# A change to a kernel

A Trainium2 kernel in Tile. Each change is traced through the code before it is run; then its result is given, and at the end why.

## The inputs

From the reference program:

~~~python
D_MODEL = 1024
BATCH = 1
SEQ = 1024
DEPTH = 2
CHUNK = 64
Q_BLOCK = 128
N_MIXERS = 2
N_HEADS = 16
HEAD_DIM = 64
D_ATT = N_HEADS * HEAD_DIM
SSM_GROUP = 16
D_SSM = D_MODEL
N_GROUPS = D_SSM // SSM_GROUP
STATE = 64
_FF_RAW = -(-8 * D_MODEL // 3)
D_FF = -(-_FF_RAW // 256) * 256
N_FOX = (DEPTH + 1) // 2
N_S5 = DEPTH // 2
EPS = 1e-6
DT_MIN = 1e-3
DT_MAX = 1e-1
kernel_name = 'hybrid_fox_s5_sandwich_trunk'
~~~

The reference program's inputs, by name, type and shape:

~~~text
x: float32 [1, 1024, 1024]
fox_w_in: float32 [1, 1024, 4112]
fox_b_f: float32 [1, 16]
fox_q_gain: float32 [1, 64]
fox_k_gain: float32 [1, 64]
fox_w_out: float32 [1, 1024, 1024]
s5_w_in: float32 [1, 1024, 1024]
s5_log_dt: float32 [1, 64]
s5_lam_re: float32 [1, 64, 64]
s5_lam_im: float32 [1, 64, 64]
s5_b_re: float32 [1, 64, 64, 16]
s5_b_im: float32 [1, 64, 64, 16]
s5_c_re: float32 [1, 64, 16, 64]
s5_c_im: float32 [1, 64, 16, 64]
s5_d: float32 [1, 1024]
s5_w_glu: float32 [1, 1024, 1024]
s5_w_out: float32 [1, 1024, 1024]
mix_pre_gain: float32 [2, 1024]
mix_post_gain: float32 [2, 1024]
ffn_pre_gain: float32 [2, 1024]
ffn_post_gain: float32 [2, 1024]
ffn_w_gate: float32 [2, 1024, 2816]
ffn_w_up: float32 [2, 1024, 2816]
ffn_w_down: float32 [2, 2816, 1024]
~~~

## The kernel

This version passes the check below. Parts that the changes do not touch are left out, as marked.

~~~python
import math
from contextlib import ExitStack
import concourse.bass as bass
import concourse.tile as tile
from concourse import mybir
from concourse.masks import make_identity
from concourse._compat import with_exitstack
F32 = mybir.dt.float32
F32R = mybir.dt.float32r
AF = mybir.ActivationFunctionType
ALU = mybir.AluOpType
P = 128
D = 1024
NT = 8
NH = 16
HD = 64
FF = 2816
NF = FF // P
EPS = 1e-6
NEG = -1e30
NPG = 35
LNEXP = 'natural_log_exp_and_others'
MAGIC = 1.5 * 2.0 ** 23
PROJ = (0, 1)
GP = 0
AX = 1.0
PTB = (2,)
PVB = (3,)
def f32(ap):
    return ap.bitcast(F32)
class Rings:
    def __init__(self, tc, pool, n):
        self.pool, self.n, self.uid, self.r = pool, n, 0, {}
    def set(self, **rings):
        for k, v in rings.items():
            self.r[k] = [list(v), 0]
    def __call__(self, ring, shape=(P, D), dt=F32):
        r = self.r[ring]
        pg = r[0][r[1] % len(r[0])]
        r[1] += 1
        self.uid += 1
        return self.pool.tile(list(shape), dt, tag=f"p{pg}", name=f"{ring}_{self.uid}")
def weave(*streams):
    st = [[g, 0.0, max(t, 1e-6)] for g, t in streams]
    while st:
        s = min(st, key=lambda e: e[1] / e[2])
        try:
            s[1] += next(s[0])
        except StopIteration:
            st.remove(s)
def run(g):
    for _ in g:
        pass
def chain(*gs):
    for g in gs:
        yield from g
class Trunk:
    def __init__(self, ctx, tc, A, out):
        self.tc, self.nc, self.A, self.out = tc, tc.nc, A, out
        nc = self.nc
        mk = lambda name, bufs, **k: ctx.enter_context(tc.tile_pool(name=name, bufs=bufs, **k))
        self.cst = mk("cst", 1)
        self.hp = mk("hp", 4)
        self.pp = mk("pp", 1)
        self.sm = mk("sm", 4)
        self.ps = mk("ps", 1, space=bass.MemoryType.PSUM).tile([P, 8 * 512], F32, name="ps")
        self.nS, self.slots = 0, (0, 2)
        self.dr = mk("dr", 1, space=bass.MemoryType.DRAM)
        self.uid = 0
        self.R = Rings(tc, self.pp, NPG)
        self.R.set(raw=[0, 1, 2], wh=[3, 4], wl=[5, 6])
        self.B = {}
        c = self.cst
        self.ident = c.tile([P, P], F32, name="ident")
        make_identity(nc, self.ident)
        self.eps = c.tile([P, 1], F32, name="eps")
        nc.vector.memset(self.eps, EPS)
        self.one = c.tile([P, 1], F32, name="one")
        nc.vector.memset(self.one, 1.0)
        self.lsub, self.proj = nc.vector, PROJ
        self.W, self.loaded, self.cut, self.taken, self.done = [], [], [], 0, {None}
    def nm(self, s):
        self.uid += 1
        return f"{s}{self.uid}"
    def S(self, name, shape=(P, D)):
        self.nS += 1
        return self.bank(self.slots[self.nS % len(self.slots)], 2, shape)
    def bank(self, i, n, shape):
        m = 1
        for x in shape[1:]:
            m *= x
        ps = self.ps[:, i * 512:i * 512 + m]
        if len(shape) == 3:
            ps = ps.rearrange("p (a b) -> p a b", b=shape[2])
        elif len(shape) == 4:
            ps = ps.rearrange("p (a b c) -> p a b c", b=shape[2], c=shape[3])
        return ps
    def pb(self, ring, shape=(P, 512)):
        r = self.B.setdefault(ring, [0])
        bank = ring[r[0] % len(ring)]
        r[0] += 1
        return self.bank(4 + bank, 1, shape)
    def small(self, name, shape=(P, 1)):
        return self.sm.tile(list(shape), F32, tag=name, name=self.nm(name))
    def dram(self, name, shape):
        return self.dr.tile(list(shape), F32, tag=name, name=name)
    def bcast(self, v, n, parts=P):
        return bass.AP(tensor=v.tensor, offset=v.offset, ap=[[0, parts], [1, n]])
    def plan(self, *items):
        self.W += items
    def _load(self, i):
        if i < len(self.W) and i == len(self.loaded) and self.W[i][3] in self.done:
            src, shape = self.W[i][:2]
            raw = self.R("raw", shape)
            self.nc.sync.dma_start(raw, src)
            self.loaded.append(raw)
    def _cut(self, i):
        if i < len(self.W) and i == len(self.cut) and self.W[i][4] in self.done:
            self._load(i)
            src, shape, rings = self.W[i][:3]
            raw = self.loaded[i]
            if callable(rings):
                self.cut.append(rings(raw))
            else:
                h, l = self.R(rings[0], shape, F32R), self.R(rings[1], shape, F32R)
                self.split(h, l, raw)
                self.cut.append((h, l))
            self._load(i + 1)
            self._load(i + 2)
    def split(self, h, l, src):
        self.nc.scalar.copy(h, src)
        self.lsub.tensor_sub(l, src, f32(h))
    def take(self, ahead=1):
        i = self.taken
        self.taken += 1
        for j in range(i, i + 1 + ahead):
            self._cut(j)
        return self.cut[i]
    def cols(self, W, col):
        return (W[:, col:col + P].rearrange("(k p) n -> p k n", p=P), (P, 8, P), ("wh", "wl"), None, None)
    def rows(self, W, row, rings):
        return (W[row:row + P, :], (P, D), rings, None, None)
    def mm3(self, ps, lh, ll, rh, rl, start, stop):
        mm = self.nc.tensor.matmul
        mm(ps, lh, rh, start=start, stop=False)
        mm(ps, lh, rl, start=False, stop=False)
        mm(ps, ll, rh, start=False, stop=stop)
    def fm(self, ps, w, hT, half, step=4):
        wh, wl = w
        h, l = hT[half]
        for k in range(8):
            self.mm3(ps, wh[:, k, :], wl[:, k, :], h[:, k, :], l[:, k, :], k == 0, k == 7)
            if k % step == step - 1:
                yield 0.65 * step
    def new_hT(self):
        return [tuple(self.hp.tile([P, 8, 512], F32R, tag="H", name=self.nm("hT")) for _ in range(2))
                for _ in range(2)]
    def rstd(self, src, junk, cuts=1, out=None):
        nc = self.nc
        V = nc.vector
        ss, n = self.small("ss"), D // cuts
        for i in range(cuts):
            s = slice(i * n, i * n + n)
            part = self.small("sp") if i else ss
            nc.scalar.activation(junk[:, s], src[:, s], AF.Square, accum_out=part)
            if i:
                V.tensor_add(ss, ss, part)
        rt = self.small("rt")
        self.sqrt = nc.scalar.activation(rt, ss, AF.Sqrt, bias=self.eps, scale=1.0 / D)
        v, t, rr = self.small("vv"), self.small("tt"), self.small("rr") if out is None else out
        V.tensor_scalar(v, ss, -0.5 / D, -0.5 * EPS, op0=ALU.mult, op1=ALU.add)
        V.reciprocal(rr, rt)
        V.scalar_tensor_tensor(t, rr, v, rr, op0=ALU.mult, op1=ALU.mult)
        V.scalar_tensor_tensor(rr, t, 1.5, rr, op0=ALU.add, op1=ALU.mult)
        return rr
    def norm(self, src, gain, out, pool=False):
        nc = self.nc
        rr = self.rstd(src, out)
        if pool:
            nc.gpsimd.tensor_mul(out, src, gain)
            self.poolop = nc.gpsimd.tensor_scalar(out, out, rr, 1.0, op0=ALU.mult, op1=ALU.mult)
        else:
            nc.vector.scalar_tensor_tensor(out, src, rr, gain, op0=ALU.mult, op1=ALU.mult)
    def to_fm(self, xn, hl, banks):
        nc = self.nc
        for k0 in (0, 4):
            ps = self.pb(banks, (P, 4, P))
            for k in range(4):
                nc.tensor.transpose(ps[:, k, :], xn[:, (k0 + k) * P:(k0 + k + 1) * P], self.ident)
            h, l = hl(k0)
            nc.scalar.copy(h, ps)
            nc.vector.tensor_sub(l, ps, f32(h))
    def hT_dst(self, hT, tb):
        h, l = hT[tb // 4]
        c = (tb % 4) * P
        return lambda k0: (h[:, k0:k0 + 4, c:c + P], l[:, k0:k0 + 4, c:c + P])
    def gain(self, ring, v):
        g = self.R(ring)
        self.nc.sync.dma_start(g, self.bcast(v, D))
        return g
    def fox_setup(self):
        nc, A, c = self.nc, self.A, self.cst
        self.bones = c.tile([P, P], F32R, name="bones")
# ... lines 204 to 206 left out
        self.cmask = c.tile([P, P], F32, name="cmask")
        nc.gpsimd.memset(self.cmask, 0.0)
        nc.gpsimd.affine_select(out=self.cmask, in_=self.cmask, compare_op=ALU.is_ge, fill=NEG, base=0,
                                pattern=[[-1, P]], channel_multiplier=1)
        self.gcol = []
        for nm_, s in (("fox_q_gain", HD ** -0.5), ("fox_k_gain", 1.0)):
            t = c.tile([P, 1], F32, name=nm_ + "c")
# ... lines 214 to 217 left out
            nc.vector.tensor_scalar_mul(t, t, -0.5 * s)
            self.gcol.append(t)
        self.bf = c.tile([NH, 1], F32, name="bf")
        v = A["fox_b_f"]
# ... lines 222 to 229 left out
    def forget_logits(self, hT):
        nc, R = self.nc, self.R
# ... lines 232 to 234 left out
        for hf in range(2):
            ps = self.pb(self.proj)
            h, l = hT[hf]
            for k in range(8):
# ... lines 239 to 241 left out
                nc.tensor.matmul(ps[0:48], wfs[:, k, 0:48], h[:, k, :], start=(k == 0), stop=(k == 7))
            s = slice(hf * 512, hf * 512 + 512)
            nc.scalar.copy(t1[:, s], ps[32:48])
            nc.vector.scalar_tensor_tensor(z[:, s], ps[0:NH], self.bf, t1[:, s], op0=ALU.add, op1=ALU.add)
            yield 3.4
        self.fgt = z, t1, ones
    def forget_sum(self):
        nc = self.nc
        z, t1, ones = self.fgt
        nc.scalar.activation(t1, z, AF.Abs)
        nc.scalar.activation(t1, t1, AF.Exp, scale=-1.0)
        nc.scalar.activation(t1, t1, AF.Ln, bias=self.one[0:NH])
        nc.vector.tensor_scalar_mul(z, z, -1.0)
        nc.vector.scalar_tensor_tensor(t1, z, 0.0, t1, op0=ALU.max, op1=ALU.add)
        nc.vector.tensor_tensor_scan(z, ones, t1, 0.0, op0=ALU.mult, op1=ALU.add)
        nc.sync.dma_start(self.negc, z)
    def qk_proj(self, w, hT, hf, st):
        nc = self.nc
        if "p" not in st:
            st["p"] = [self.R(f"p{i}", dt=F32R) for i in st["pages"]]
        ps = self.pb(self.proj)
        yield from self.fm(ps, w, hT, hf)
        X, Y = st[hf] = self.R("pt", (P, 2, 512)), self.R("pt", (P, 2, 512), F32R)
        nc.scalar.activation(X[:, 0], ps, AF.Square)
        nc.vector.tensor_copy(X[:, 1], ps)
        nc.scalar.copy(Y[:, 0], X[:, 0])
        nc.vector.tensor_sub(Y[:, 1], X[:, 0], f32(Y[:, 0]))
    def qk_norm(self, which, hf, st):
        nc = self.nc
        X, Y = st[hf]
        p2 = self.pb(self.proj)
# ... lines 273 to 278 left out
        nc.vector.scalar_tensor_tensor(qs, qs, self.gcol[which], r, op0=ALU.mult, op1=ALU.mult)
        nc.vector.scalar_tensor_tensor(t, p2, HD * EPS, t, op0=ALU.add, op1=ALU.mult)
        nc.vector.scalar_tensor_tensor(qs, t, -3.0, qs, op0=ALU.add, op1=ALU.mult)
        s = slice(hf * 512, hf * 512 + 512)
        for i in range(2):
            r, r2 = slice(i * 64, i * 64 + 64), slice(64 - i * 64, 128 - i * 64)
            p = st["p"][i]
            h, h2 = p[r, s], p[r2, s]
# ... lines 287 to 292 left out
    def v_proj(self, w, hT, res, between):
# ... lines 294 to 297 left out
        def tr(hf):
            p2 = self.pb(self.proj, (P, 4, 2, HD))
            for i in range(4):
                tb = hf * 4 + i
                nc.tensor.transpose(p2[:, i].rearrange("p a b -> p (a b)"), vf[:, tb * P:tb * P + P], self.ident)
            nc.scalar.copy(vt[hf][:, :, :, 0:HD], p2)
            nc.vector.tensor_sub(vt[hf][:, :, :, HD:P], p2, f32(vt[hf][:, :, :, 0:HD]))
        for hf in range(2):
# ... lines 306 to 308 left out
            if hf:
                tr(0)
                yield 0.5
            else:
                yield from between
        tr(1)
        yield 0.5
    def qkv(self, hT, res, hp):
        v = []
        q = dict(pages=[9, 11] if hp == 0 else self.qkp[0])
        k = dict(pages=[7, 8, 10] if hp == 0 else self.qkp[1])
        self.qkp = [q["pages"][0], k["pages"][0]], ([12, 13, 14] if hp == 0 else self.qkp[2]), [q["pages"][1]] + k["pages"][1:]
        if hp == 0:
            self.lsub = self.nc.gpsimd
            with self.tc.issue_after(self.poolop.ins):
                wq, wk = self.take(), self.take(0)
            self.lsub = self.nc.vector
# ... lines 326 to 329 left out
            self.proj = (0, 1, 2, 3)
            with self.tc.issue_after(self.sqrt.ins):
                self.nc.scalar.preload_act_table_set(LNEXP)
            self.forget_sum()
# ... lines 334 to 337 left out
            yield from self.qk_norm(0, 1, q)
        else:
            wk = self.take()
            yield from self.qk_proj(wk, hT, 0, k)
# ... lines 342 to 348 left out
            yield from self.qk_norm(0, 0, q)
        last = self.qk_norm(0, 1, q) if hp else self.qk_norm(1, 1, k)
        yield from self.v_proj(wv, hT, v, last)
        res.update(q=q["p"], k=k["p"], v=v)
    def gate(self, hp, o, hT, og_d):
        nc = self.nc
        w = self.take()
        sg = self.R("pt")
        og = self.R("pt" if hp < 7 else "ogk", (P, 8, P))
        for hf in range(2):
            ps = self.pb(self.proj)
            yield from self.fm(ps, w, hT, hf)
            nc.scalar.copy(sg[:, hf * 512:hf * 512 + 512], ps)
        a = nc.scalar.activation(sg, sg, AF.Sigmoid)
        with self.tc.issue_after(a.ins):
            b = nc.scalar.preload_act_table_set(LNEXP)
        nc.vector.tensor_mul(og, o[hp].rearrange("p (a b) -> p b a", b=8), sg.rearrange("p (a b) -> p b a", b=8))
        if hp < 7:
            nc.sync.dma_start(og_d[hp * P:hp * P + P, :], og.rearrange("p a b -> p (a b)"))
        else:
            self.lastk = og
        self.done.add(f"og{hp}" if hp < 7 else "og")
    def attend(self, c, o):
        nc = self.nc
        units = [(h, qb) for h in range(NH) for qb in range(8)]
        An, pt, Pt, pv = {}, {}, {}, {}
        def load_bias(h):
            An[h] = self.R("An")
            nc.sync.dma_start(An[h], self.bcast(self.negc[h:h + 1, :], D))
        def scores(h, qb):
            q, k, kl = c[h // 2]["q"][h % 2], c[h // 2]["k"][h % 2], c[h // 2]["k"][2]
            r = slice(h % 2 * 64, h % 2 * 64 + 64)
            nk = (qb + 1) * P
            qs = slice(qb * P, nk)
            ps = self.S("S")
            for c0 in range(0, nk, 512):
# ... lines 385 to 387 left out
            nc.vector.tensor_add(ps[:, qs], ps[:, qs], self.cmask)
            m, nm = self.small("mx"), self.small("nm")
            nc.vector.tensor_tensor_reduce(out=ps[:, :nk], in0=ps[:, :nk], in1=An[h][:, :nk], op0=ALU.add, op1=ALU.max,
                                           scale=1.0, scalar=-3e38, accum_out=m)
# ... lines 392 to 455 left out
        self.R.set(pt=list(range(25, 29)))
        att = self.attend(c, o)
        held = [next(att)]
        def until(hp):
            while held and held[0][1] <= hp:
                yield held[0][0]
                held.clear()
                for x in att:
                    held.append(x)
                    break
        for hp in range(8):
# ... lines 467 to 475 left out
    def pre_out(self, n):
        self.wo_pre = []
        for _ in range(n):
            self.wo_pre.append(self.take())
            yield 2.0
    def out_proj(self, xload, gpost, gpre, x_d):
        nc, R = self.nc, self.R
        ws = self.wo_pre
        act = self.take()
        while len(ws) < 8:
            ws.append(self.take())
        hT = self.new_hT()
        g1, g2 = self.gain("gn", gpost), self.gain("gn", gpre)
        def after(tb, ps):
            x, y = R("x"), R("y")
            nc.sync.dma_start(x, xload(tb))
            self.norm(ps, g1, y)
            nc.vector.tensor_add(x, x, y)
            nc.sync.dma_start(x_d[:, tb, :], x)
            y = R("y")
            self.norm(x, g2, y)
            return y
        pend = []
        for tb in range(8):
            sh, sl = act if tb == 0 else self.take()
            ps = self.S("pso")
            for k in range(8):
                for c in (slice(0, 512), slice(512, 1024)):
                    self.mm3(ps[:, c], sh[:, k, :], sl[:, k, :], ws[k][0][:, c], ws[k][1][:, c], k == 0, k == 7)
                if k == 3 and pend:
                    t, y = pend.pop(0)
                    self.to_fm(y, self.hT_dst(hT, t), (0, 1, 2, 3))
            pend.append((tb, after(tb, ps)))
        for t, y in pend:
            self.to_fm(y, self.hT_dst(hT, t), (0, 1, 2, 3))
        return hT
    def ffn_plan(self, i, sizes, extra=()):
        A = self.A
        Wg, Wu, Wd = A["ffn_w_gate"][i], A["ffn_w_up"][i], A["ffn_w_down"][i]
        parts, f0 = [], 0
        for n in sizes:
            parts.append(tuple(range(f0, f0 + n)))
            f0 += n
        prev = ()
        for fs in parts + [()]:
            for f in fs[:1]:
                self.plan(self.cols(Wg, f * P), self.cols(Wu, f * P))
            for f in prev:
                self.plan(self.rows(Wd, f * P, ("wdh", "wdl")))
            if not fs:
                self.plan(*extra)
            for f in fs[1:]:
                self.plan(self.cols(Wg, f * P), self.cols(Wu, f * P))
            prev = fs
        return parts
    def ffn(self, parts, hT, finish, beside=iter(()), extra=0):
        nc, R = self.nc, self.R
        m = [None] * 8
        def gu(f):
            wg = self.take()
            wu = self.take()
            pg, pu = self.S("pg"), self.S("pu")
            s = R("s")
            gh, gl = R("gh", dt=F32R), R("gl", dt=F32R)
            for hf in range(2):
                c = slice(hf * 512, hf * 512 + 512)
                run(self.fm(pg[:, c], wg, hT, hf))
                with self.tc.issue_after(self.sqrt.ins):
                    nc.scalar.activation(s[:, c], pg[:, c], AF.Silu)
                run(self.fm(pu[:, c], wu, hT, hf))
                nc.vector.tensor_mul(s[:, c], s[:, c], pu[:, c])
                nc.scalar.copy(gh[:, c], s[:, c])
                nc.vector.tensor_sub(gl[:, c], s[:, c], f32(gh[:, c]))
            return gh, gl
        def down(fs, g, pi):
            w = [self.take() for f in fs]
            n = len(fs)
            for tb in range(8):
                t = slice(tb * P, tb * P + P)
                if pi == 0:
                    m[tb] = R("m")
                for nh in range(2):
                    c = slice(nh * 512, nh * 512 + 512)
                    ps = self.pb((0, 1, 2, 3))
                    for j in range(n):
                        self.mm3(ps, g[j][0][:, t], g[j][1][:, t], w[j][0][:, c], w[j][1][:, c], j == 0, j == n - 1)
                    if pi == 0:
                        nc.scalar.copy(m[tb][:, c], ps)
                    else:
                        nc.vector.tensor_add(m[tb][:, c], m[tb][:, c], ps)
                if pi == len(parts) - 1:
                    finish(tb, m[tb])
                    if tb < extra:
                        self.take()
        prev = None
        for pi, fs in enumerate(parts):
            g = [gu(fs[0])]
            if prev is not None:
                down(*prev)
            next(beside, None)
            for f in fs[1:]:
                g.append(gu(f))
                next(beside, None)
            prev = (fs, g, pi)
        down(*prev)
    def exp(self, x, out, tmp):
        V = self.nc.vector
        n, r, q = tmp(), tmp(), tmp()
        V.tensor_scalar(r, x, -87.3, 88.7, op0=ALU.max, op1=ALU.min)
        V.tensor_scalar(n, r, 1.0 / math.log(2.0), MAGIC, op0=ALU.mult, op1=ALU.add)
        V.tensor_scalar_sub(n, n, MAGIC)
        V.tensor_scalar(n, n, -126.0, 127.0, op0=ALU.max, op1=ALU.min)
        hi = 0.693359375
        V.scalar_tensor_tensor(r, n, -hi, r, op0=ALU.mult, op1=ALU.add)
        V.scalar_tensor_tensor(r, n, hi - math.log(2.0), r, op0=ALU.mult, op1=ALU.add)
        V.tensor_scalar_mul(q, r, 1.0 / 5040)
        for k in (720, 120, 24, 6, 2, 1):
            V.scalar_tensor_tensor(q, q, 1.0 / k, r, op0=ALU.add, op1=ALU.mult)
        V.tensor_scalar(n, n, 127.0, 2.0 ** 23, op0=ALU.add, op1=ALU.mult)
        e = tmp()
        V.tensor_copy(e.bitcast(mybir.dt.int32), n)
        V.scalar_tensor_tensor(q, q, 1.0, e, op0=ALU.add, op1=ALU.mult)
        V.scalar_tensor_tensor(out, x, -87.3, q, op0=ALU.is_ge, op1=ALU.mult)
    def s5_small(self):
        nc, A, c, R = self.nc, self.A, self.cst, self.R
        V = nc.vector
# ... lines 602 to 604 left out
        def tmp2():
            cnt[0] += 1
            return rw[:, cnt[0] - 1, 0:2]
# ... lines 608 to 611 left out
        self.exp(dt, dt, tmp2)
        dtb = dt[:, :, None].to_broadcast([32, 2, HD])
        for i in range(2):
            V.tensor_mul(rw[:, 2 + i].rearrange("a (b p) -> a b p", b=2), rw[:, i].rearrange("a (b p) -> a b p", b=2), dtb)
# ... lines 616 to 620 left out
        def tmp():
            used[0] += 1
            return w[:, used[0] - 1]
        L = [tmp() for _ in range(4)]
# ... lines 625 to 632 left out
        m8 = self.m8 = c.tile([P, 32], F32, name="m8")
# ... lines 634 to 636 left out
        hpi = c.tile([P, 1], F32, name="hpi")
# ... lines 638 to 644 left out
        C3 = 2 * math.pi - C1 - C2
        ts(n, ang, 1.0 / (2 * math.pi), MAGIC, op0=ALU.mult, op1=ALU.add)
        V.tensor_scalar_sub(n, n, MAGIC)
        for k, (x, o) in zip((C1, C2, C3), ((ang, r), (r, r), (r, r))):
            stt(o, n, -k, x, op0=ALU.mult, op1=ALU.add)
        ts(r, r, 3.1415925, -3.1415925, op0=ALU.min, op1=ALU.max)
        nc.scalar.activation(sn, r, AF.Sin)
# ... lines 652 to 671 left out
        def powers(X, top):
            n = 1
            while n < top:
                c_ = min(n, top - n)
                self.cmul(X[:, 0, n + 1:n + 1 + c_], X[:, 1, n + 1:n + 1 + c_], X[:, 0, 1:1 + c_], X[:, 1, 1:1 + c_],
                          X[:, 0, n:n + 1].to_broadcast([P, c_, 32]), X[:, 1, n:n + 1].to_broadcast([P, c_, 32]),
                          kk[:, 0, :c_], kk[:, 1, :c_])
                n += c_
# ... lines 680 to 682 left out
        z = self.z = c.tile([P, 2, 32], F32, name="z5")
# ... lines 684 to 686 left out
        tt(u2, lim, lim, op=ALU.mult)
        tt(u1, u1, u2, op=ALU.add)
        V.reciprocal(u1, u1)
        V.tensor_scalar_add(nre, ar, -1.0)
        for o, (a1, b1, a2, b2), op in ((0, (nre, lre, ai, lim), ALU.add), (1, (ai, lre, nre, lim), ALU.subtract)):
            tt(u2, a1, b1, op=ALU.mult)
            tt(u3, a2, b2, op=ALU.mult)
# ... lines 694 to 696 left out
    def cmul(self, ore, oim, xr, xi, yr, yi, k1, k2):
        tt = self.nc.vector.tensor_tensor
        tt(k1, xr, yr, op=ALU.mult)
        tt(k2, xi, yi, op=ALU.mult)
        tt(ore, k1, k2, op=ALU.subtract)
        tt(k1, xr, yi, op=ALU.mult)
        tt(k2, xi, yr, op=ALU.mult)
        tt(oim, k1, k2, op=ALU.add)
    def s5_params(self):
        nc, A, R = self.nc, self.A, self.R
        for _ in range(2):
# ... lines 708 to 713 left out
        nc.vector.tensor_scalar_mul(braw[:, 1], braw[:, 1], -1.0)
        self.bb = R("bb", (P, 2, 32, 16))
        zr, zi = (self.z[:, i, :, None].to_broadcast([P, 32, 16]) for i in range(2))
        self.cmul(self.bb[:, 0], self.bb[:, 1], braw[:, 0], braw[:, 1], zr, zi, kk[:, 0], kk[:, 1])
        yield
        craw = [R(f"s5w{i}", (P, 8, 2, HD)) for i in range(2)]
        for i, k in enumerate(("s5_c_re", "s5_c_im")):
            for d in range(2):
                nc.sync.dma_start(craw[i][:, :, d], A[k][0].rearrange("(t g) c p -> (g c) t p", g=8))
        self.cc = R("cc", (P, 2, 32, 16))
        for i in range(2):
            ps = self.S("psC", (P, 8, P))
            for t in range(8):
                nc.tensor.transpose(ps[:, t], craw[i][:, t].rearrange("p d s -> p (d s)"), self.ident)
            for d in range(2):
                r = slice(d * 64, d * 64 + 64)
                nc.scalar.copy(self.cc[r, i].rearrange("p (t a) c -> p t a c", t=8),
                               ps[r].rearrange("p t (a b c) -> p t a b c", b=2, c=16)[:, :, :, d])
        yield
        self.T_d, self.rot_d, self.cp_d = (self.dram(n, [8, P, D]) for n in ("T_d", "rot_d", "cp_d"))
        self.KT_d = self.dram("KT_d", [8, 16, D])
        sh, G = (P, 4, 8, 16), nc.gpsimd
        half = [slice(i * 64, i * 64 + 64) for i in range(2)]
        def finish(ch, bp):
            ps = self.S("psT", (P, 4, 2, P))
            for q in range(4):
                for i in range(2):
                    nc.tensor.transpose(ps[:, q, i], bp[:, i, q].rearrange("p j c -> p (j c)"), self.ident)
            T = R("s5w1", (P, D))
            nc.scalar.copy(T, ps.rearrange("p a b c -> p (a b c)"))
            nc.sync.dma_start(self.T_d[ch], T)
        bp = None
        for ch in range(8):
            if ch:
                finish(ch - 1, bp)
            pr = slice(4 * ch, 4 * ch + 4)
            rot, k = R("s5w0", sh[:1] + (2,) + sh[1:]), R("s5w1", sh[:1] + (2,) + sh[1:])
            def e1(i):
                return self.R1[:, i, :, pr].rearrange("p n a -> p a n")[:, :, None, :].to_broadcast(sh)
            def e2(i):
                return self.R2[:, i, :, pr].rearrange("p n a -> p a n")[:, :, :, None].to_broadcast(sh)
            self.prod(G, rot[:, 0], e1(0), e2(0), e1(1), e2(1), ALU.subtract, k[:, 0])
            self.prod(G, rot[:, 1], e1(0), e2(1), e1(1), e2(0), ALU.add, k[:, 1])
            nc.sync.dma_start(self.rot_d[ch], rot.rearrange("p i a b c -> p (i a b c)"))
            cp, kg = R("s5w0", (P, 4, 2, 8, 16)), R("s5w1", (P, 2, 4, 8, 16))
            for i, op in enumerate((ALU.add, ALU.subtract)):
                G.tensor_tensor(kg[:, 0], self.coef(self.cc, i, pr), self.pwr(0, 0, pr), op=ALU.mult)
                G.tensor_tensor(kg[:, 1], self.coef(self.cc, 1 - i, pr), self.pwr(1, 0, pr), op=ALU.mult)
                for gi in range(2):
                    nc.scalar.copy(self.bs[half[i], :, gi], self.bb[half[gi], i, pr])
                    G.tensor_tensor(cp[half[i], :, gi], kg[half[gi], 0], kg[half[gi], 1], op=op)
            cp = cp.rearrange("p q g t c -> p q g (t c)")
            nc.sync.dma_start(self.cp_d[ch], cp.rearrange("p q g n -> p (q g n)"))
            dd = self.dd
            v = A["s5_d"][0]
            nc.sync.dma_start(dd.rearrange("p a b -> p (a b)"),
                              bass.AP(tensor=v.tensor, offset=v.offset + ch * P, ap=[[0, 16], [1, P]]))
            G.tensor_mul(dd, dd, self.ident[0:16, None, 0:16].to_broadcast([16, 8, 16]))
            yield
            pk = self.S("psK", (P, 4, P))
            for q in range(4):
                for gi in range(2):
                    nc.tensor.matmul(pk[gi * 64:gi * 64 + 16, q], self.bs[:, q, gi], cp[:, q, gi], start=True, stop=True)
            KT = R("s5w1", (16, 4, 2, P))
            for gi in range(2):
                nc.scalar.copy(KT[:, :, gi], pk[gi * 64:gi * 64 + 16])
            KT = KT.rearrange("p q g n -> p (q g) n")
            G.tensor_add(KT[:, :, 0:16], KT[:, :, 0:16], dd)
            nc.sync.dma_start(self.KT_d[ch], KT.rearrange("p g n -> p (g n)"))
            bp, k = R("s5w0", (P, 2, 4, 8, 16)), R("s5w1", (P, 2, 4, 8, 16))
            self.prod(G, bp[:, 0], self.coef(self.bb, 0, pr), self.pwr(0, 1, pr), self.coef(self.bb, 1, pr),
                      self.pwr(1, 1, pr), ALU.subtract, k[:, 0])
            self.prod(G, bp[:, 1], self.coef(self.bb, 0, pr), self.pwr(1, 1, pr), self.coef(self.bb, 1, pr),
                      self.pwr(0, 1, pr), ALU.add, k[:, 1])
            yield
        finish(7, bp)
    def pwr(self, i, o, pr):
        return self.pw[:, i, o:o + 8, pr].rearrange("p n a -> p a n")[:, :, :, None].to_broadcast((P, 4, 8, 16))
    def coef(self, X, i, pr):
        return X[:, i, pr, None, :].to_broadcast((P, 4, 8, 16))
    def prod(self, eng, out, x1, y1, x2, y2, op, k):
        eng.tensor_tensor(out, x1, y1, op=ALU.mult)
        eng.tensor_tensor(k, x2, y2, op=ALU.mult)
        eng.tensor_tensor(out, out, k, op=op)
    def s5_tables(self, ch):
        R, dma = self.R, self.nc.sync.dma_start
        T, rot = R("T", (P, 4, 2, P)), R("rot", (P, 2, 4, P))
        dma(T.rearrange("p a b c -> p (a b c)"), self.T_d[ch])
        dma(rot.rearrange("p a b c -> p (a b c)"), self.rot_d[ch])
        self.tab[ch] = [T, rot]
        yield
        cp = R("cp", (P, 4, 2, P))
        dma(cp.rearrange("p a b c -> p (a b c)"), self.cp_d[ch])
        self.tab[ch].append(cp)
        if ch < 3:
            self.M.append(R("M", (P, 8, P)))
            self.nc.gpsimd.memset(self.M[ch], 0.0)
        M, KT = self.M[ch % 3], self.KT_d[ch].rearrange("p (g n) -> p g n", n=P)
        for j in range(8):
            s = 7 - j
            dma(M[j * 16:j * 16 + 16, :, s * 16:], KT[:, :, 0:P - s * 16])
    def s5_states(self, ch):
        nc, R = self.nc, self.R
        V = nc.vector
        T, rot = self.tab[ch][:2]
        cs, sn = rot[:, 0], rot[:, 1]
        ps = self.S("psu", (P, 8, P))
        for g in range(8):
            nc.tensor.transpose(ps[:, g], self.U[ch][:, g].rearrange("p j c -> p (j c)"), self.ident)
        u = R("u", (P, 8, P))
        nc.scalar.copy(u, ps)
        yield 0.9
        E = [self.pb((0, 1), (P, 4, P)) for _ in range(2)]
        for q in range(4):
            for gi in range(2):
                r = slice(gi * 64, gi * 64 + 64)
                for i in range(2):
                    self.E[ch] = nc.tensor.matmul(E[i][r, q], T[:, q, i, r], u[:, 2 * q + gi], start=True, stop=True)
        yield 3.4
        Z, k = R("Z", (P, 2, 4, P)), R("k", (P, 2, 4, P))
        V.tensor_mul(Z[:, 0], cs, E[0])
        V.tensor_mul(k[:, 0], sn, E[1])
        V.tensor_mul(Z[:, 1], cs, E[1])
        V.tensor_mul(k[:, 1], sn, E[0])
        V.tensor_add(Z[:, 0], Z[:, 0], k[:, 0])
        V.tensor_sub(Z[:, 1], Z[:, 1], k[:, 1])
        yield 0.1
        for i in range(2):
            for q in range(4):
                V.tensor_tensor_scan(k[:, i, q], self.m8[:, 4 * ch + q:4 * ch + q + 1].to_broadcast([P, P]), Z[:, i, q],
                                     0.0, op0=ALU.mult, op1=ALU.add)
        yield 0.1
        S = R("S5", (P, 4, 2, P))
        V.memset(S[:, :, :, 0:1], 0.0)
        a, b_ = slice(0, P - 1), slice(1, P)
        for i, op in enumerate((ALU.subtract, ALU.add)):
            W = R("W", (P, 2, 4, P))
            V.tensor_mul(W[:, 0, :, a], cs[:, :, a], k[:, i, :, a])
            V.tensor_mul(W[:, 1, :, a], sn[:, :, a], k[:, 1 - i, :, a])
            for gi in range(2):
                r, r2 = slice(i * 64, i * 64 + 64), slice(gi * 64, gi * 64 + 64)
                nc.gpsimd.tensor_tensor(S[r, :, gi, b_], W[r2, 0, :, a], W[r2, 1, :, a], op=op)
        self.st[ch] = u, S
        yield 0.1
    def s5_out(self, ch, yT):
        nc, R = self.nc, self.R
        cp, M = self.tab[ch][2], self.M[ch % 3]
        u, S = self.st[ch]
        Y = R("Y", (P, 8, P))
        py = [self.pb((2, 3), (P, 4, P)) for _ in range(2)]
        for gi in range(2):
            with self.tc.issue_after(self.E[min(ch + 1, 7)].ins):
                for q in range(4):
                    nc.tensor.matmul(py[gi][:, q], u[:, 2 * q + gi], M[:, 2 * q + gi], start=True, stop=False)
                    nc.tensor.matmul(py[gi][:, q], S[:, q, gi], cp[:, q, gi], start=False, stop=True)
            nc.scalar.activation(Y.rearrange("p t (q g c) -> p g q t c", g=2, c=16)[:, gi],
                                 py[gi].rearrange("p q (t c) -> p q t c", c=16), AF.Gelu_apprx_tanh)
            yield 2.6
        yield 0.1
        ps = self.S("psY", (P, 8, P))
        for t in range(8):
            self.ytr = nc.tensor.transpose(ps[:, t], Y[:, t], self.ident)
        for hf in range(2):
            h, l = yT[hf]
            src = ps[:, hf * 4:hf * 4 + 4].rearrange("p a b -> p (a b)")
            nc.scalar.copy(h[:, ch], src)
            nc.vector.tensor_sub(l[:, ch], src, f32(h[:, ch]))
        yield 0.9
    def s5_w_in_cut(self, k):
        def cut(raw):
            if k == 0:
                self.wi5 = self.new_hT()
            for hf in range(2):
                h, l = self.wi5[hf]
                s = raw[:, hf * 512:hf * 512 + 512]
                self.nc.scalar.copy(h[:, k], s)
                self.nc.gpsimd.tensor_sub(l[:, k], s, f32(h[:, k]))
        return cut
    def s5_in(self, tb, x, rr):
        nc = self.nc
        h, l = self.R("ih", (P, 8, P), F32R), self.R("il", (P, 8, P), F32R)
        for k0 in (0, 4):
            ps = self.pb((0, 1, 2, 3), (P, 4, P))
            for k in range(4):
                nc.tensor.transpose(ps[:, k], x[:, (k0 + k) * P:(k0 + k + 1) * P], self.ident)
            for k in range(4):
                g = self.g5[:, k0 + k:k0 + k + 1]
                nc.scalar.activation(h[:, k0 + k], ps[:, k], AF.Copy, scale=g)
            for k in range(4):
                g = self.g5[:, k0 + k:k0 + k + 1]
                nc.vector.scalar_tensor_tensor(l[:, k0 + k], ps[:, k], g, f32(h[:, k0 + k]), op0=ALU.mult,
                                               op1=ALU.subtract)
        pu = self.S("psU", (P, 2, 512))
        for hf in range(2):
            wh, wl = self.wi5[hf]
            for k in range(8):
                self.mm3(pu[:, hf], h[:, k], l[:, k], wh[:, k], wl[:, k], k == 0, k == 7)
            for c in range(4):
                u, p = self.U[4 * hf + c][:, :, 7 - tb], pu[:, hf, c * P:c * P + P].rearrange("p (g c) -> p g c", c=16)
                if c % 2:
                    nc.scalar.activation(u, p, AF.Copy, scale=rr)
                else:
                    nc.vector.tensor_scalar_mul(u, p, rr)
    def s5_mix(self):
        yT = self.new_hT()
        st = {0: self.s5_states(0), 1: self.s5_states(1)}
        def step(ch, n=1):
            for _ in range(n):
                if ch in st:
                    next(st[ch], None)
        run(self.s5_tables(2))
        step(0, 8)
        step(1, 2)
        for ch in range(8):
            out = self.s5_out(ch, yT)
            tab = self.s5_tables(ch + 3) if ch < 5 else iter(())
            next(tab, None)
            step(ch + 1)
            if ch == 7:
                with self.tc.issue_after(self.ytr.ins):
                    next(gl)
            next(out)
            next(out)
            step(ch + 1)
            if ch + 2 < 8:
                st[ch + 2] = self.s5_states(ch + 2)
                step(ch + 2)
            if ch == 6:
                gl = self.glu_start(yT)
                next(gl)
            step(ch + 1)
            next(out, None)
            next(out, None)
            step(ch + 2)
            run(tab)
        return yT
    def glu_start(self, yT):
        self.R.set(wh=[4, 3], wl=[6, 5])
        self.glu0 = {}
        def start(f, ps):
            w = self.take(1 - f)
            self.glu0[f] = [(p, self.fm(p, w, yT, hf, 2)) for hf, p in enumerate(ps)]
            for _ in range(2):
                for p, g in self.glu0[f]:
                    next(g)
        ps = self.S("pglu", (P, 2, 512))
        self.slots = (2 - self.slots[self.nS % 2],)
        start(0, [ps[:, 0], ps[:, 1]])
        yield
        for p, g in self.glu0[0]:
            next(g)
        start(1, [self.pb((0, 1)) for _ in range(2)])
        yield
    def glu(self, yT, gs_d):
        nc, R = self.nc, self.R
        self.slots = (0, 2)
        self.wo_pre = []
        for f in range(8):
            w = self.take() if f not in self.glu0 else None
            gt = R("gt" if f < 7 else "gtk")
            if f >= 1:
                self.wo_pre.append(self.take())
            for hf in range(2):
                s = slice(hf * 512, hf * 512 + 512)
                ps, g = self.glu0[f][hf] if f in self.glu0 else (self.pb((0, 1, 2, 3)), None)
                run(g or self.fm(ps, w, yT, hf))
                sg = R("sg5", (P, 512))
                nc.scalar.activation(sg, ps, AF.Sigmoid)
                h, l = yT[hf]
                nc.vector.tensor_add(gt[:, s], f32(h[:, f]), f32(l[:, f]))
                nc.vector.tensor_mul(gt[:, s], gt[:, s], sg)
            if f < 7:
                nc.sync.dma_start(gs_d[f * P:f * P + P, :], gt)
                if f == 6:
                    self.done.add("gs6")
            else:
                self.lastk = gt.rearrange("p (a b) -> p a b", b=P)
        self.done.add("gs")
@with_exitstack
def trunk(ctx: ExitStack, tc: tile.TileContext, A, out):
    T = Trunk(ctx, tc, A, out)
    nc, R = T.nc, T.R
    rg = lambda a, b: list(range(a, b))
    Wi = A["fox_w_in"][0]
    og_d = T.dram("og_d", [D, D])
    gs_d = T.dram("gs_d", [D, D])
    x1_d, x2_d, x3_d = (T.dram(f"x{i}_d", [P, 8, D]) for i in (1, 2, 3))
    def wo(W, k):
        return T.rows(W, k * P, ("woh", "wol"))
    def act_plan(src, name):
        def cut(tb):
            def f(raw):
                h, l = R("wh", (P, 8, P), F32R), R("wl", (P, 8, P), F32R)
                T.split(h[:, 0:7], l[:, 0:7], raw)
                T.split(h[:, 7], l[:, 7], T.lastk[:, tb])
                return h, l
            return f
        return [(src[0:7 * P, tb * P:tb * P + P].rearrange("(k p) n -> p k n", p=P), (P, 7, P), cut(tb), name + "6",
                  name) for tb in range(8)]
    for hp in range(8):
        if hp == 0:
            T.plan(*(T.cols(Wi, j * D) for j in range(3)))
        it = [[T.cols(Wi, j * D + (hp + 1) * P) for j in (1, 0, 2)]] if hp < 7 else []
        if hp:
            it.insert(GP, [T.cols(Wi, 3 * D + (hp - 1) * P)])
        for x in it:
            T.plan(*x)
    act = act_plan(og_d, "og")
    wos = [wo(A["fox_w_out"][0], k) for k in range(8)]
    T.plan(*wos[:4], T.cols(Wi, 3 * D + 7 * P), act[0], *wos[4:], *act[1:])
    parts0 = T.ffn_plan(0, [2] * 11,
                        [T.rows(A["s5_w_in"][0], k * P, T.s5_w_in_cut(k)) for k in range(8)])
    for f in range(8):
        T.plan(T.cols(A["s5_w_glu"][0], f * P))
        if f >= 1:
            T.plan(wo(A["s5_w_out"][0], f - 1))
    act = act_plan(gs_d, "gs")
    T.plan(act[0], wo(A["s5_w_out"][0], 7), *act[1:])
    parts1 = T.ffn_plan(1, [2] * 9 + [4])
    OUTR = dict(woh=rg(7, 15), wol=rg(15, 23), x=[23, 24], y=[25, 26, 27], gn=[28, 29, 30])
    FFNR = dict(gh=rg(7, 10), gl=rg(10, 13), wdh=rg(13, 16), wdl=rg(16, 19), m=rg(19, 27), s=[27, 28])
    OUT0 = dict(x=[23, 24], y=[25, 26, 27],
                gn=[21, 22], ogk=[32])
    R.set(**FFNR)
    R.set(pw=[29], R1=[30], R2=[31], s5t0=[34], s5t1=[32], s5t2=[33], s5w0=[28], s5w1=[32], fx=[32, 4], fj=[28, 6],
          ih=[7, 10], il=[13, 16], U=[8, 9, 11, 12, 14, 15, 17, 18], bb=[34], cc=[33],
          cp=[34, 21, 7], T=[33, 22, 13], M=[30, 23, 16], rot=[29, 24, 10], u=[25, 8], Z=[19, 28], k=[20, 32],
          S5=[26, 9], Y=[27], W=[2, 31], gt=[31, 32], sg5=[33], gtk=[34])
    R.set(**{f"p{i}": [i] for i in range(7, 15)}, vt=rg(15, 19), pth=rg(19, 22), ptl=rg(22, 25), pt=rg(25, 29) + [23, 24], An=[29, 30], Pt=[31, 32],
          o=[33, 34], x=[15, 16, 17, 18, 22, 13], y=[30, 12, 14], gn=[33], wf=[34], wr=[32], fg=[19, 20, 21])
    x0 = A["x"][0]
    hT = T.new_hT()
    g0 = []
    def first_norm(tbs, banks):
        for tb in tbs:
            T.norm(xs[tb], g0[0], ys[tb], tb % 2 == 1)
            T.to_fm(ys[tb], T.hT_dst(hT, tb), banks)
            yield 1.0
    xs, ys = {}, {}
    for tb in range(8):
        xs[tb], ys[tb] = R("x"), R("y")
        nc.sync.dma_start(xs[tb], x0[tb * P:tb * P + P, :])
        if tb == 0:
            g0.append(T.gain("gn", A["mix_pre_gain"][0]))
        if tb == 3:
            T._load(0)
            T._load(1)
    T.fox_setup()
    run(first_norm(range(0, 4), (0, 1, 2, 3)))
    T.fox(hT, og_d, first_norm(range(4, 8), (2, 3)), OUT0)
    xr = x0.rearrange("(p b) d -> p b d", b=8)
    hT = T.out_proj(lambda tb: xr[:, tb, :], A["mix_post_gain"][0], A["ffn_pre_gain"][0], x1_d)
    R.set(**FFNR)
    orr = out[0].rearrange("(p b) d -> p b d", b=8)
    gp = []
    ys = []
    def fin0(tb, m):
        if not gp:
            gp.append(T.gain("s", A["ffn_post_gain"][0]))
            R.set(wh=[3], wl=[5])
        x = R("fx")
        nc.sync.dma_start(x, x1_d[:, tb, :])
        rr = T.rstd(m, R("fj"))
        nc.vector.scalar_tensor_tensor(m, m, rr, gp[0], op0=ALU.mult, op1=ALU.mult)
        nc.vector.tensor_add(m, x, m)
        nc.sync.dma_start(x2_d[:, tb, :], m)
        ys.append((m, T.rstd(m, R("fj"), out=T.rr5[:, tb:tb + 1])))
    R.set(s=[27])
    T.ffn(parts0, hT, fin0, T.s5_params(), 8)
    T.U = [R("U", (P, 8, 8, 16)) for _ in range(8)]
    T.tab, T.st, T.E, T.M = {}, {}, {}, []
    R.set(raw=[0, 1])
    for tb in range(8):
        T.s5_in(tb, *ys[tb])
        if tb in (0, 5):
            run(T.s5_tables(tb // 5))
    yT = T.s5_mix()
    R.set(raw=[0, 1, 2], **OUTR)
    T.glu(yT, gs_d)
    hT = T.out_proj(lambda tb: x2_d[:, tb, :], A["mix_post_gain"][1], A["ffn_pre_gain"][1], x3_d)
    R.set(**FFNR)
    R.set(gh=[7, 8, 9, 29], gl=[10, 11, 12, 30], wdh=[13, 14, 15, 31], wdl=[16, 17, 18, 32])
    gp1 = []
    def fin1(tb, m):
        if not gp1:
            R.set(x=[3, 4], y=[5, 6], j=[0, 1])
            gp1.append(T.gain("s", A["ffn_post_gain"][1]))
        x, y = R("x"), R("y")
        nc.sync.dma_start(x, x3_d[:, tb, :])
        cuts = 2 if tb == 7 else 1
        n = D // cuts
        for i in range(0, D, n):
            (nc.gpsimd if tb < 6 else nc.vector).tensor_mul(y[:, i:i + n], m[:, i:i + n], gp1[0][:, i:i + n])
        rr = T.rstd(m, R("j"), cuts)
        for i in range(0, D, n):
            s = slice(i, i + n)
            nc.vector.scalar_tensor_tensor(x[:, s], y[:, s], rr, x[:, s], op0=ALU.mult, op1=ALU.add)
            nc.sync.dma_start(orr[:, tb, s], x[:, s])
    T.ffn(parts1, hT, fin1)
_INS = ['x', 'fox_w_in', 'fox_b_f', 'fox_q_gain', 'fox_k_gain', 'fox_w_out', 's5_w_in', 's5_log_dt', 's5_lam_re',
        's5_lam_im', 's5_b_re', 's5_b_im', 's5_c_re', 's5_c_im', 's5_d', 's5_w_glu', 's5_w_out', 'mix_pre_gain',
        'mix_post_gain', 'ffn_pre_gain', 'ffn_post_gain', 'ffn_w_gate', 'ffn_w_up', 'ffn_w_down']
_OUTS = [((1, 1024, 1024), 'float32')]
def kernel(**inputs):
    import numpy as _np
    import concourse.bacc as _bacc
    import concourse.tile as _tile
    from concourse import mybir as _mybir
    from concourse.bass_utils import run_bass_kernel_spmd as _run
    nc = _bacc.Bacc("TRN2", target_bir_lowering=False, num_devices=1)
    arrays, args = {}, {}
    for name in _INS:
        a = _np.ascontiguousarray(inputs[name])
        arrays[f"in_{name}_dram"] = a
        args[name] = nc.dram_tensor(f"in_{name}_dram", a.shape, _mybir.dt.from_np(a.dtype), kind="ExternalInput").ap()
    outs = []
    for i, (shape, dtype) in enumerate(_OUTS):
        dt = _mybir.dt.from_np(_np.dtype(dtype))
        outs.append(nc.dram_tensor(f"out_{i}_dram", shape, dt, kind="ExternalOutput").ap())
    with _tile.TileContext(nc) as tc:
        trunk(tc, args, outs[0])
    r = _run(nc, [arrays], core_ids=[0])
    return r.results[0]["out_0_dram"]
~~~

## The check

Each version is built for the chip and then run in the instruction-level simulator with its race detector on. The run must end, and the outputs must be finite and agree with the reference within bounds. A version can fail by a data race, a semaphore race, a deadlock, NaN or inf, wrong values, a read of memory that it has not written, or a refusal by the build. The simulator fills memory that was never written with NaN and refuses most reads of bytes that still belong to an earlier tile. Tile gives a tile its slot at its first write; tiles of one tag take their slots in the order in which the code first writes them, while other ready work may be reordered; a deadlock over slots is found when the kernel is built.

## Change 1, to the kernel above

~~~diff
--- before.py
+++ after.py
@@ -23,6 +23,7 @@
 MAGIC = 1.5 * 2.0 ** 23
 PROJ = (0, 1)
 GP = 0
+LAG = 4
 AX = 1.0
 PTB = (2,)
 PVB = (3,)
@@ -40,6 +41,11 @@
         r[1] += 1
         self.uid += 1
         return self.pool.tile(list(shape), dt, tag=f"p{pg}", name=f"{ring}_{self.uid}")
+class Half:
+    def __init__(self, parts, hf):
+        self.t, self.c = parts, slice(hf * 512, hf * 512 + 512)
+    def __getitem__(self, i):
+        return self.t[i[1] // 4][:, i[1] % 4, self.c]
 def weave(*streams):
     st = [[g, 0.0, max(t, 1e-6)] for g, t in streams]
     while st:
@@ -903,28 +909,44 @@
                 g = self.g5[:, k0 + k:k0 + k + 1]
                 nc.vector.scalar_tensor_tensor(l[:, k0 + k], ps[:, k], g, f32(h[:, k0 + k]), op0=ALU.mult,
                                                op1=ALU.subtract)
-        pu = self.S("psU", (P, 2, 512))
         for hf in range(2):
             wh, wl = self.wi5[hf]
+            pu = self.bank(2 * hf + tb % 2, 1, (P, 512))
             for k in range(8):
-                self.mm3(pu[:, hf], h[:, k], l[:, k], wh[:, k], wl[:, k], k == 0, k == 7)
+                self.mm3(pu, h[:, k], l[:, k], wh[:, k], wl[:, k], k == 0, k == 7)
             for c in range(4):
-                u, p = self.U[4 * hf + c][:, :, 7 - tb], pu[:, hf, c * P:c * P + P].rearrange("p (g c) -> p g c", c=16)
+                u, p = self.U[4 * hf + c][:, :, 7 - tb], pu[:, c * P:c * P + P].rearrange("p (g c) -> p g c", c=16)
                 if c % 2:
                     nc.scalar.activation(u, p, AF.Copy, scale=rr)
                 else:
                     nc.vector.tensor_scalar_mul(u, p, rr)
-    def s5_mix(self):
-        yT = self.new_hT()
+            yield
+    def s5_mix(self, fill):
+        parts = [], []
+        yT = [tuple(Half(p, hf) for p in parts) for hf in range(2)]
         st = {0: self.s5_states(0), 1: self.s5_states(1)}
+        self.slots = (0,)
         def step(ch, n=1):
             for _ in range(n):
                 if ch in st:
                     next(st[ch], None)
-        run(self.s5_tables(2))
+        step(0, 3)
+        next(fill)
         step(0, 8)
-        step(1, 2)
+        step(1)
+        tab = self.s5_tables(2)
+        next(tab)
+        next(fill)
+        run(tab)
+        step(1)
+        next(fill)
         for ch in range(8):
+            if ch == 2:
+                run(fill)
+                self.slots = (0, 2)
+            if ch in (0, 2):
+                for p in parts:
+                    p.append(self.hp.tile([P, 4, D], F32R, tag="H", name=self.nm("yT")))
             out = self.s5_out(ch, yT)
             tab = self.s5_tables(ch + 3) if ch < 5 else iter(())
             next(tab, None)
@@ -938,6 +960,10 @@
             if ch + 2 < 8:
                 st[ch + 2] = self.s5_states(ch + 2)
                 step(ch + 2)
+            if ch == 4:
+                self.done.add("glu")
+                self._load(self.taken)
+                self._load(self.taken + 1)
             if ch == 6:
                 gl = self.glu_start(yT)
                 next(gl)
@@ -946,9 +972,10 @@
             next(out, None)
             step(ch + 2)
             run(tab)
+            next(fill, None)
         return yT
     def glu_start(self, yT):
-        self.R.set(wh=[4, 3], wl=[6, 5])
+        self.R.set(wh=[3, 13], wl=[5, 16])
         self.glu0 = {}
         def start(f, ps):
             w = self.take(1 - f)
@@ -967,6 +994,7 @@
     def glu(self, yT, gs_d):
         nc, R = self.nc, self.R
         self.slots = (0, 2)
+        R.set(wh=[4, 3], wl=[6, 5])
         self.wo_pre = []
         for f in range(8):
             w = self.take() if f not in self.glu0 else None
@@ -1024,7 +1052,7 @@
     parts0 = T.ffn_plan(0, [2] * 11,
                         [T.rows(A["s5_w_in"][0], k * P, T.s5_w_in_cut(k)) for k in range(8)])
     for f in range(8):
-        T.plan(T.cols(A["s5_w_glu"][0], f * P))
+        T.plan(T.cols(A["s5_w_glu"][0], f * P)[:3] + (("glu",) * 2 if f == 0 else (None,) * 2))
         if f >= 1:
             T.plan(wo(A["s5_w_out"][0], f - 1))
     act = act_plan(gs_d, "gs")
@@ -1036,9 +1064,9 @@
                 gn=[21, 22], ogk=[32])
     R.set(**FFNR)
     R.set(pw=[29], R1=[30], R2=[31], s5t0=[34], s5t1=[32], s5t2=[33], s5w0=[28], s5w1=[32], fx=[32, 4], fj=[28, 6],
-          ih=[7, 10], il=[13, 16], U=[8, 9, 11, 12, 14, 15, 17, 18], bb=[34], cc=[33],
-          cp=[34, 21, 7], T=[33, 22, 13], M=[30, 23, 16], rot=[29, 24, 10], u=[25, 8], Z=[19, 28], k=[20, 32],
-          S5=[26, 9], Y=[27], W=[2, 31], gt=[31, 32], sg5=[33], gtk=[34])
+          ih=[7, 13, 14, 17, 27], il=[10, 16, 15, 18, 3], U=[8, 9, 11, 12, 19, 20, 21, 22], bb=[34], cc=[33],
+          cp=[34, 17, 7], T=[33, 23, 27], M=[30, 18, 10], rot=[29, 24, 3], u=[25, 8], Z=[4], k=[6],
+          S5=[26, 9], Y=[11], W=[28, 32], gt=[31, 32], sg5=[33], gtk=[34])
     R.set(**{f"p{i}": [i] for i in range(7, 15)}, vt=rg(15, 19), pth=rg(19, 22), ptl=rg(22, 25), pt=rg(25, 29) + [23, 24], An=[29, 30], Pt=[31, 32],
           o=[33, 34], x=[15, 16, 17, 18, 22, 13], y=[30, 12, 14], gn=[33], wf=[34], wr=[32], fg=[19, 20, 21])
     x0 = A["x"][0]
@@ -1080,14 +1108,19 @@
         ys.append((m, T.rstd(m, R("fj"), out=T.rr5[:, tb:tb + 1])))
     R.set(s=[27])
     T.ffn(parts0, hT, fin0, T.s5_params(), 8)
-    T.U = [R("U", (P, 8, 8, 16)) for _ in range(8)]
+    T.U = [R("U", (P, 8, 8, 16)) for _ in range(4)]
     T.tab, T.st, T.E, T.M = {}, {}, {}, []
     R.set(raw=[0, 1])
+    ins = [T.s5_in(tb, *ys[tb]) for tb in range(8)]
     for tb in range(8):
-        T.s5_in(tb, *ys[tb])
-        if tb in (0, 5):
-            run(T.s5_tables(tb // 5))
-    yT = T.s5_mix()
+        next(ins[tb])
+        if tb == LAG:
+            T.U += [R("U", (P, 8, 8, 16)) for _ in range(4)]
+        if tb >= LAG:
+            next(ins[tb - LAG])
+        if tb in (0, 7):
+            run(T.s5_tables(tb // 7))
+    yT = T.s5_mix(next(i) for i in ins[8 - LAG:])
     R.set(raw=[0, 1, 2], **OUTR)
     T.glu(yT, gs_d)
     hT = T.out_proj(lambda tb: x2_d[:, tb, :], A["mix_post_gain"][1], A["ffn_pre_gain"][1], x3_d)
~~~

### Trace

1. The hunks, in order.
- `LAG = 4` is a constant. `Half` maps `[:, ch]` or `[:, k, :]` to `t[ch // 4][:, ch % 4, c]`.
- `s5_in` becomes a generator. `pu` is `self.bank(2 * hf + tb % 2, 1, (P, 512))`, banks 0/1 for hf 0 and 2/3 for hf 1, with a `yield` after each half.
- `s5_mix(fill)`: yT becomes four `[P, 4, D]` tiles of tag "H", two named at ch 0 and two at ch 2. `slots` is (0,) until ch 2, and fills are interleaved.
- At ch 4 "glu" joins `done` and two raw loads are issued.
- `glu_start` sets wh=[3,13], wl=[5,16]; `glu` sets wh=[4,3], wl=[6,5].
- The plan gates the first glu weight on "glu".
- Rings ih, il, U, cp, T, M, rot, Z, k, S5, Y, W get new pages.
- The driver issues hf 0 of all tb, hf 1 lagging by 4, and tables 1 at tb 7.

2. `Half` and the generators. `yT[hf]` is a pair (h, l). `h[:, ch]` gives i[1]=ch, so ch 5 reads `t[1][:, 1, hf*512:+512]`, shape (P, 512), matching `src`; `fm` passes `h[:, k, :]`, same result. `next(i) for i in ins[4:]` resumes each generator for its second yield, so no StopIteration escapes inside the generator expression. The hf 1 halves of tb 0..3 run at tb 4..7, after `T.U +=`. Closed.

3. Does U hold every column before it is read? U[0..3] come from hf 0, finished at tb 7, before `step(0, 3)`. U[4..7] come from hf 1: ins[4], [5], [6] run before the loop and ins[7] at the end of ch 0. U[4] is first read by `s5_states(4)`, stepped at ch 2, after `run(fill)`. All eight indices `7 - tb` are written. Closed.

4. "H" slots, bufs=4, 16 KiB each in both shapes (8*512 = 4*1024). wi5 occupies all four. wi5[0] is last read by hf 0 of tb 7, so its two slots serve the yT tiles for ch 0..3, first written in `s5_out(0)`. wi5[1] is last read by the fourth fill, at the end of ch 0; the second yT pair is first written at ch 4. `glu_start` at ch 6 reads k 0..3, and at ch 7 k 4, 5, all written. Closed.

5. ih/il pages by tb: ih 7, 13, 14, 17, 27, 7, 13, 14; il 10, 16, 15, 18, 3, 10, 16, 15. At tb 5 page 7 returns; ih(0) was last read at tb 4. Page 27 held `gp`, last read in `fin0`, and page 3 a gate/up weight, whose products precede. Gating glu 0 also keeps the look-ahead cut of the last FFN take from putting it on page 3. U[4..7] on 19..22 replace m[0..3], read at tb 0..3. Closed.

6. Tables. Tables 1 at tb 7: T on 23 (m[4], read tb 4), rot on 24 (m[5]), cp on 17 and M on 18 (ih(3), il(3), read by `next(ins[3])` just before). Tables 2: T on 27 and rot on 3 follow the first fill, which reads ih(4), il(4). cp on 7 and M on 10 follow the second fill, which reads ih(5), il(5). Later: tables 3..7 reuse each page one trip or more after the last reader; for example rot(5) on 3 comes at ch 2, rot(2)'s last read (step five of states 2) at ch 1. Closed.

7. Single Z=[4], k=[6]. states(0) runs steps 1..3, then 4 and 5, before states(1) reaches step 3 at ch 0. states(2) reaches step 3 at ch 1, after states(1) ended at ch 0. One live pair at a time. W uses 28 for i=0 and 32 for i=1, u uses 25 (m[6]) and 8 (U[0], already transposed), S5 uses 26 (m[7]) and 9 (U[1], already transposed). Closed.

8. Y=[11] is also U[2]'s page. At ch 0 `next(out)` writes Y(0) by the Gelu activation, but U[2] is read only afterwards, by the transposes of `step(ch + 2)`. Does this make a cycle? Y(0) waits for U[2]'s release, which waits for its eight transposes. Those write banks 0-1, whose earlier reader is the copy to u(1), before the Gelu in code. u(1) sits on page 8, already free. The py matmuls need u(0), M, S(0), cp and the banks 6, 7, fresh since `s5_in`, so neither they nor the transposes need Y(0). `issue_after(self.E[1].ins)` binds only the py matmuls to an earlier matmul. The transposes that read Y come in the third `next(out)`. So no edge leads from Y(0) back to U[2]'s readers; since other ready work may be reordered, the transposes go first and the Gelu follows. First writes on the tag stay in code order, U[2] then Y(0). No deadlock.

9. Could ACT block instead? The copy of psu(2) into u(2) follows the Gelu in code, but U[2]'s release needs only the transposes on TensorE. Whichever ACT order results, the release comes. Page 25 for u(2) needs the py matmuls alone. Closed.

10. PSUM. All banks belong to one tile, so accesses are tracked. Each `pu` group fills one 512-column bank from k 0 to 7 with no other group open in it, which meets the Trainium skill's PSUM page rule that a `first_mm` clears the whole bank's bits on the 32-partition quadrants the matmul writes. With slots (0,), S stays on banks 0-1 while fills use 2-3. At ch 6 slots is (0, 2) again, so `self.slots[self.nS % 2]` is in range. Evacuation is by ScalarE and VectorE only, legal for PSUM.

11. E existence: `step(1)` twice before the loop sets `E[1]`; each trip ends with `step(ch + 2)` setting the next. No KeyError.

12. Weights. All s5_w_in takes are done, so at ch 4 `taken == len(loaded)`: glu 0 loads into page 0, glu 1 into 1. At ch 6 the cuts take 3/5 and 13/16; rot(5) left page 3 at ch 4, and ih(6), il(6) left 13/16 before the loop. In `glu`, wo 0 takes 7/15 and glu 2 takes 4/6, after Z and k. wo 1's low half takes 16 at f=2, after glu 1 is consumed at f=1; glu 3 takes 3/5, after f=0. The reset raw ring gives page 0 again only after wo 0's cut. Closed.

13. Weighing. The page lifetimes, indices, banks and gating hold on the traced trips. The riskiest new access is Y(0) on page 11 ahead of U[2]'s reads; it is closed because those transposes need nothing that follows Y(0), though it leans on the build reordering ready work. The forecast is a pass.

Verdict before the run: it passes the check (chance of passing: 82 in 100).

### Result

The version passed the check.

## Why change 1 passed

A near version deadlocked:

~~~text
DeadlockException: Deadlock detected!
Tile T_1110_13198 (needed by I-13200, InstDMACopy from kernel.py::807) is waiting for a slot of tag 'p33' of pool 'pp' (bufs=1); all of that tag's slots are held by T_1073_12490.
Tile rot_1111_13199 (needed by I-13201, InstDMACopy from kernel.py::808) is waiting for a slot of tag 'p29' of pool 'pp' (bufs=1); all of that tag's slots are held by rot_1074_12491.
Tile cp_1119_13287 (needed by I-13288, InstDMACopy from kernel.py::812) is waiting for a slot of tag 'p34' of pool 'pp' (bufs=1); all of that tag's slots are held by cp_1075_12494.
[cut]
~~~

From that version to this one:

~~~diff
--- before.py
+++ after.py
@@ -961,4 +961,8 @@
                 st[ch + 2] = self.s5_states(ch + 2)
                 step(ch + 2)
+            if ch == 4:
+                self.done.add("glu")
+                self._load(self.taken)
+                self._load(self.taken + 1)
             if ch == 6:
                 gl = self.glu_start(yT)
@@ -1049,5 +1053,5 @@
                         [T.rows(A["s5_w_in"][0], k * P, T.s5_w_in_cut(k)) for k in range(8)])
     for f in range(8):
-        T.plan(T.cols(A["s5_w_glu"][0], f * P))
+        T.plan(T.cols(A["s5_w_glu"][0], f * P)[:3] + (("glu",) * 2 if f == 0 else (None,) * 2))
         if f >= 1:
             T.plan(wo(A["s5_w_out"][0], f - 1))
~~~

The place most easily broken is page 3. The new rings put `il=[10, 16, 15, 18, 3]` and `rot=[29, 24, 3]` there, and `fin0` sets `wh=[3]`, `wl=[5]`. The last `s5_w_in` take in `down` looks one entry ahead, to glu weight 0. The plan line now gives that entry `("glu",) * 2`, so `_load` and `_cut` both refuse it until `self.done.add("glu")` at ch 4. Its cut waits for `glu_start` at ch 6, after `il(4)`, `rot(2)` and `rot(5)` have left page 3.

Without the gate, that take writes the glu high half on page 3 before `il(4)`. The page frees only after the glu products, which need yT. yT needs U[0], whose tb 4 column needs `il(4)`: a cycle. The message is cut and does not show p3. Its visible lines likely are the tail: T on p33, rot on p29 and cp on p34 are chapter 3's tiles, waiting for chapter 0's, whose states can never run.

The deciding rule, that same-tag tiles take slots in code order of first write, comes from the check's text; the page clash from the code. In the kernel before the change no S5 ring used page 3 or 5, so an early glu cut was harmless.

On a chip. No chip run of this version is shown, and a pass in the simulator leaves that open.

The trace in hindsight. The forecast was right. Step 5 decided it: "Gating glu 0 also keeps the look-ahead cut of the last FFN take from putting it on page 3" is the near version's fault, though step 13 ranked Y(0) as riskier.

Step 1 is false in listing S5 among the rings that "get new pages": `S5=[26, 9]` stands in both the removed and the added line.

Step 6 is false in "tables 3..7 reuse each page one trip or more after the last reader": cp(3) is written by `run(tab)` at the end of ch 0, the trip in which `s5_out(0)` reads cp(0).

Step 8 is false in "come in the third `next(out)`": yields 2.6, 2.6 and 0.1 precede them, so they run in the fourth. Its reliance on the build reordering the U[2] transposes ahead of the Gelu is settled by the pass for the build and simulator.

To carry over. When a ring change gives new tiles a page that a prefetched weight also uses, find when the look-ahead first writes that weight and whether its last reader depends on the new tiles; if it does, give one of them another page, or let a gate on the prefetch hold until the new tiles' first writes stand ahead of the weight's in code.
